# A change to a kernel

A Trainium2 kernel in raw Bass. Each change is traced through the code before it is run; then its result is given, and at the end why.

## The inputs

From the reference program:

~~~python
D_MODEL = 1024
BATCH = 1
SEQ = 256
DEPTH = 1
MIX_WIDTH = D_MODEL
N_MLSTM_HEADS = 4
MLSTM_HEAD_DIM = 128
MLSTM_WIDTH = N_MLSTM_HEADS * MLSTM_HEAD_DIM
N_SB_HEADS = 8
SB_HEAD_DIM = 64
SB_WIDTH = N_SB_HEADS * SB_HEAD_DIM
CONV_WIDTH = 4
MLSTM_CHUNK = 128
SB_BLOCK = 128
PROJ_WIDTH = 4 * MLSTM_WIDTH + 2 * N_MLSTM_HEADS + 3 * SB_WIDTH
PROJ_SPLITS = (2 * MLSTM_WIDTH, 3 * MLSTM_WIDTH, 4 * MLSTM_WIDTH,
               4 * MLSTM_WIDTH + N_MLSTM_HEADS, 4 * MLSTM_WIDTH + 2 * N_MLSTM_HEADS)
MEM_TOKENS = 256
N_XATTN_HEADS = 4
XATTN_HEAD_DIM = D_MODEL // N_XATTN_HEADS
PEER_HEADS = 8
PEER_N_KEYS = 128
PEER_N_EXPERTS = PEER_N_KEYS * PEER_N_KEYS
PEER_TOPK = 16
PEER_QUERY_DIM = 256
PEER_HALF = PEER_QUERY_DIM // 2
PEER_CHUNK = 128
EPS = 1e-6
DEPTH_2 = 2
N_META = 16
D_CONV = 512
CONV_A_WIDTH = 3
DN_HEADS = 4
DN_HEAD_DIM = 128
DN_DIM = DN_HEADS * DN_HEAD_DIM
DN_CONV_WIDTH = 4
DN_CHUNK = 64
D_MIX = D_CONV + DN_DIM
SWA_HEADS = 16
SWA_KV_HEADS = 4
def setup_inputs(seed=0):
    out = dict(first_inputs(seed))
    for name, value in second_inputs(seed + 1).items():
        if name != "x":
            out[name + "_2"] = value
    return out
def setup_inputs(seed=0):
    import zlib
    import numpy as np
    out = dict(_drawn_inputs(seed))
    spreads = {}
    factors = {'conv_b': 2.932,
     'igate_b': 64.0,
     'mlstm_norm_g': 3.519,
     'sb_norm_g': 3.438,
     'xattn_norm_g': 8.0,
     'mem_norm_g': 8.0,
     'ffn_norm_g': 7.608,
     'dn_norm_w_2': 3.315,
     'swa_q_norm_w_2': 8.0,
     'swa_k_norm_w_2': 8.0,
     'swa_sinks_2': 8.0}
    for name, (base, spread) in spreads.items():
        noise = np.random.default_rng([zlib.crc32(name.encode()), seed]).standard_normal(out[name].shape)
        drawn = base * np.exp(spread * noise) if base else spread * noise
        out[name] = __import__('jax').numpy.asarray(drawn.astype(out[name].dtype))
    for name, factor in factors.items():
        out[name] = (out[name] * factor).astype(out[name].dtype)
    return out
~~~

## The kernel

This version passes the check below. Parts that the changes do not touch are left out, as marked.

~~~python
from contextlib import ExitStack
import numpy as np
import concourse.bass as bass
from concourse import mybir
F32 = mybir.dt.float32
F32R = mybir.dt.float32r
U32 = mybir.dt.uint32
ALU = mybir.AluOpType
ACT = mybir.ActivationFunctionType
AX = mybir.AxisListType
P = 128
T1 = 256
T2 = 272
D = 1024
NC = 8
EPS = 1e-6
NEG = -1.0e30
LOWEST = -3.0e38
NSLOT = 4
SLOTW = 2048
CHUNKS = [(0, 16), (16, 128), (144, 128)]
LEVELS = [1, 2, 4, 8, 16, 32, 64]
VEC = [("mix_g", 8), ("xat_g", 8), ("mem_g", 8), ("ffn_g", 8), ("fin_g", 8), ("conv_w", 32), ("conv_b", 8),
       ("ml_g", 4), ("sb_g", 4), ("an0", 8), ("an1", 8), ("fn0", 8), ("fn1", 8), ("conv_a", 12), ("dn_conv", 48),
       ("dn_g", 1), ("sq_g", 1), ("sk_g", 1), ("sinks", 16), ("fc0", 66), ("fc1", 66),
# ... lines 26 to 32 stand in the diff
        out[name] = (at, n)
        at += n
    return out, at
VCOL, NVEC = columns(VEC)
CCOL, NCON = columns(CON)
# ... lines 38 to 44 stand in the diff
        self.name, self.sem, self.n, self.items, self.seen = name, sem, 0, [], {}
    def wait(self, toks):
        for t in toks:
            if t is None:
                continue
            if isinstance(t, list):
                self.wait(t)
                continue
            sem, v = t
            if self.seen.get(sem.name, 0) < v:
                self.seen[sem.name] = v
                self.items.append(("wait", sem, v))
    def op(self, fn, *toks):
        self.wait(toks)
        self.n += 1
        self.items.append(("op", fn, self.sem, 1))
        return (self.sem, self.n)
    def quiet(self, fn):
        self.items.append(("op", fn, None, 0))
    def dma(self, fn, sem, *toks):
        self.wait(toks)
        self.items.append(("op", fn, sem, 16))
    def run(self, eng):
        for it in self.items:
            if it[0] == "wait":
                eng.wait_ge(it[1], it[2])
            else:
                ins = it[1](eng)
                if it[2] is not None:
                    ins.then_inc(it[2], it[3])
class Ring:
    def __init__(self, bufs):
        self.bufs, self.marks, self.busy, self.i = bufs, [[] for _ in bufs], [False] * len(bufs), 0
    def get(self):
        free = [(self.i + n) % len(self.bufs) for n in range(len(self.bufs))]
        free = [k for k in free if not self.busy[k]]
        assert free, "all buffers are in use"
        k = free[0]
        self.i = k + 1
        self.busy[k] = True
        return k, self.bufs[k], self.marks[k]
    def idle(self):
        return not all(self.busy)
    def free(self, k, *toks):
        self.busy[k] = False
        self.marks[k] = list(toks)
def interleave(gens, depth):
    live, todo = [], list(gens)
    while live or todo:
        if todo and len(live) < depth:
            live.append(todo.pop(0))
        for g in list(live):
            try:
                next(g)
            except StopIteration:
                live.remove(g)
def together(main, side, every):
    n, live = 0, True
    for _ in main:
        n += 1
        if live and n % every == 0:
            live = next(side, None) is not None
    for _ in side:
        pass
def pipelined(gens, depth):
    live, todo = [], list(gens)
    while live or todo:
        if todo and len(live) < depth:
            live.append(todo.pop(0))
        for g in list(live):
            try:
                next(g)
            except StopIteration:
                live.remove(g)
        yield
def build(nc, d):
    top = ExitStack()
    with top:
        def sbuf(ctx, name, shape, dt=F32):
            return ctx.enter_context(nc.sbuf_tensor(name, shape, dt))
        def sem(name):
            return top.enter_context(nc.semaphore(name))
        V = Queue("vector", sem("s_v"))
        A = Queue("scalar", sem("s_a"))
        G = Queue("gpsimd", sem("s_g"))
        PE = Queue("tensor", sem("s_pe"))
        SP = Queue("sync", None)
        def barrier():
            marks = [(q.sem, q.n) for q in (V, A, G, PE) if q.n]
            for q in (V, A, G, PE):
                q.wait(marks)
        con = sbuf(top, "con", [P, NCON])
        vec = sbuf(top, "vec", [P, NVEC])
        gates1 = sbuf(top, "gates1", [P, 8, 8])
        gates2 = sbuf(top, "gates2", [P, 8, 8])
        xT = sbuf(top, "xT", [P, NC, T2])
        XR = xT[:, :, 16:T2]
        sqT = sbuf(top, "sqT", [P, NC, T2])
        rsb = sbuf(top, "rsb", [P, T2])
        slabs = sbuf(top, "slabs", [P, NSLOT, SLOTW])
        first = top.enter_context(ExitStack())
        hT = sbuf(first, "hT", [P, NC, T1])
        banks = [top.enter_context(nc.psum_tensor(f"bank{i}", [P, 512], F32)) for i in range(8)]
        PM = Ring(banks[0:2])
        PA = Ring(banks[2:8])
        def C(name, lo=0, hi=None):
            at, n = CCOL[name]
            return con[:, at + lo:at + (n if hi is None else hi)]
        def vcol(name, i, np_=P):
            at, _ = VCOL[name]
            return vec[0:np_, at + i:at + i + 1]
        ident = C("ident")
        s_in = sem("s_in")
        s_x = sem("s_x")
        s_meta = sem("s_meta")
# ... lines 160 to 165 left out
        INP = (s_in, 64)
        XIN = (s_x, 16)
        slab_sem = [sem(f"s_slab{i}") for i in range(NSLOT)]
        order = [(name, i) for name, n, _, _, _ in STREAM for i in range(n)]
        place = {key: n for n, key in enumerate(order)}
        shape = {name: (kc, f) for name, _, kc, f, _ in STREAM}
# ... lines 172 to 175 left out
        def load_slabs(upto):
            while issued[0] < min(upto, len(order)):
# ... lines 178 to 185 left out
                SP.dma(go, slab_sem[s], released.get(n - NSLOT))
# ... lines 187 to 226 left out
        def mm(out, pairs, *toks, first=True, last=True):
            PE.wait(toks)
            n = len(pairs)
            for k, pr in enumerate(pairs):
                o = pr[2] if len(pr) > 2 else out
                def go(e, o=o, l=pr[0], r=pr[1], a=(first and k == 0), b=(last and k == n - 1)):
                    return e.matmul(o, l, r, start=a, stop=b, skip_group_check=True)
                if k < n - 1:
                    PE.quiet(go)
            return PE.op(go)
        def tr(out, in_, np_, *toks):
            return PE.op(lambda e: e.transpose(out, in_, ident[0:np_, 0:np_]), *toks)
        def act(out, in_, func, *toks, bias=0.0, scale=1.0, accum=None):
            def go(e):
                if accum is not None:
                    return e.activation(out, in_, func, bias=bias, scale=scale, accum_out=accum)
                return e.activation(out, in_, func, bias=bias, scale=scale)
            return A.op(go, *toks)
        def copyA(out, in_, *toks):
            return act(out, in_, ACT.Copy, *toks)
        def copyV(out, in_, *toks):
            return V.op(lambda e: e.tensor_copy(out, in_), *toks)
        def tt(out, a, b, op, *toks, q=None):
            return (q or V).op(lambda e: e.tensor_tensor(out, a, b, op), *toks)
        def ts(out, a, s1, op0, *toks, s2=None, op1=None):
            if op1 is None:
                return V.op(lambda e: e.tensor_scalar(out, a, s1, None, op0), *toks)
            return V.op(lambda e: e.tensor_scalar(out, a, s1, s2, op0, op1), *toks)
        def stt(out, a, s, b, op0, op1, *toks):
            return V.op(lambda e: e.scalar_tensor_tensor(out=out, in0=a, scalar=s, in1=b, op0=op0, op1=op1), *toks)
        def scan(out, a, b, op0, op1, *toks):
            return V.op(lambda e: e.tensor_tensor_scan(out, a, b, 0.0, op0, op1), *toks)
        def recip(out, in_, *toks):
            return V.op(lambda e: e.reciprocal(out, in_), *toks)
        def rmax(out, in_, *toks):
            return V.op(lambda e: e.reduce_max(out, in_, AX.X), *toks)
        def rsum(out, in_, *toks):
            return V.op(lambda e: e.reduce_sum(out, in_, AX.X), *toks)
# ... lines 265 to 272 left out
        def rstd(out, ms, *toks):
            t = act(out, ms, ACT.Sqrt, *toks, bias=C("eps")[0:out.shape[0], :])
            return recip(out, out, t)
# ... lines 276 to 279 left out
        def norm(src, dst, g, T, ready, dst_free=(), eps_bank=PA):
            k, b, fr = eps_bank.get()
            PE.wait([fr])
# ... lines 283 to 294 left out
        def split(dst, c, src, *toks):
            hi, lo = dst
            t = copyA(hi[:, c, :], src, *toks)
            return tt(lo[:, c, :], src, hi[:, c, :].bitcast(F32), ALU.subtract, t)
        def proj(name, i, rhs, T, ready, evac, PM=PM, keep=False):
            w, ab, wt = terms(name, i)
            kc, f = shape[name]
            n = f // P
            for j in range(n):
                k, b, fr = PM.get()
                each_c = isinstance(ready, list) and len(ready) == kc
                PE.wait([wt, fr] if each_c else [wt, ready, fr])
                for c in range(kc):
                    m = mm(b[:, 0:T], [(w[p][:, c, j * P:(j + 1) * P], rhs[q][:, c, 0:T]) for p, q in ab],
                           ready[c] if each_c else None, first=(c == 0), last=(c == kc - 1))
                if j == n - 1:
                    terms_done(name, i, m)
                t = evac(j, b, m)
                if t is not None or not keep:
                    PM.free(k, t)
                yield k
        def proj_tok(name, i, lhs, blocks, ready, evac):
            w, ab, wt = terms(name, i)
            kc, f = shape[name]
            for n, (s, ln) in enumerate(blocks):
                k, b, fr = PM.get()
                m = mm(b[0:ln, 0:f], [(lhs[q][:, c, s:s + ln], w[p][:, c, 0:f]) for c in range(kc) for p, q in ab],
                       wt, ready, fr)
                if n == len(blocks) - 1:
                    terms_done(name, i, m)
                PM.free(k, evac(n, b, m))
                yield k
# ... lines 327 to 336 left out
        def all_steps(*gens):
            for g in gens:
                yield from g
        def drain(g):
            for _ in g:
                pass
# ... lines 343 to 365 left out
        with ExitStack() as ph:
# ... lines 367 to 378 left out
            hm = norm(XR, hT, "mix_g", T1, XIN)
# ... lines 380 to 382 left out
            def conv_evac(base):
                def go(j, b, m):
                    c = base + j
                    k, i, fr = preR.get()
                    t0 = copyA(pre[:, i, 3:3 + T1], b[:, 0:T1], m, fr)
# ... lines 388 to 397 left out
            for i in range(4):
                drain(proj("w_in", i, h1, T1, hm, conv_evac(2 * i)))
            v_ready = [None] * 4
# ... lines 401 to 406 left out
            for i in range(2):
                drain(proj_tok("w_in", 4 + i, h1, TB, hm, v_evac(i)))
# ... lines 409 to 414 left out
            for i in range(2):
                drain(proj("w_in", 6 + i, h1, T1, hm, o_evac(2 * i)))
            k, b, fr = PA.get()
            m1 = mm(b[0:4, 0:T1], [(gates1[:, c, 0:4], hT[:, c, 0:T1]) for c in range(NC)], hm, INP, fr)
            m2 = mm(b[0:4, T1:2 * T1], [(gates1[:, c, 4:8], hT[:, c, 0:T1]) for c in range(NC)])
            li, lf, Bc, cc, tmp, MR = (rows[:, i, :] for i in range(6))
            mrow = rows[:, 6:8, :]
            t1 = ts(li, b[0:4, 0:T1], vcol("ib", 0, 4), ALU.add, m1, m2, INP)
            t2 = ts(tmp, b[0:4, T1:2 * T1], vcol("fb", 0, 4), ALU.add, m2)
# ... lines 424 to 438 left out
            def mlstm(h):
                kb, bb, frb = PA.get()
# ... lines 441 to 443 left out
                PE.wait([qk_ready[h], qk_ready[4 + h], frS])
# ... lines 445 to 448 left out
                t0 = stt(ea[:, 0:T1], bb[:, 0:T1], ccol[:, 0, h:h + 1], C("nmi", 0, T1), ALU.add, ALU.add, mb, c_ready, fre)
                yield
                t1 = stt(ea[:, T1:384], bb[:, P:T1], ccol[:, 1, h:h + 1], C("nmi", T1, 384), ALU.add, ALU.add, mb)
                yield
                kx, ex, frx = t384.get()
# ... lines 454 to 462 left out
                PE.wait([tp, v_ready, frN])
# ... lines 464 to 478 left out
                tq = act(ea[:, 0:T1], ex[:, 0:T1], ACT.Square, t, mN)
# ... lines 480 to 507 left out
            s_mem = sem("s_mem")
# ... lines 509 to 522 left out
            def stick(h):
                p, lo = h // 2, 64 * (h % 2)
                hi = lo + 64
                kS, S, frS = PA.get()
                PE.wait([s_ready[("q", p)], s_ready[("k", p)], frS])
# ... lines 528 to 538 left out
                PE.wait([t, frC])
# ... lines 540 to 548 left out
                PE.wait([t, [s_ready[("v", i)] for i in range(4)], frO])
# ... lines 550 to 561 left out
                kz, sq, frz = t384.get()
# ... lines 563 to 578 left out
            for i in range(4):
                drain(proj("w_out", i, [mixed], T1, mix_ready, ev(2 * i)))
            barrier()
        with ExitStack() as ph:
            qT = sbuf(ph, "qT", [P, 8, T1])
            oT = sbuf(ph, "oT", [P, 8, T1])
            eb = Ring([sbuf(ph, f"eb{i}", [P, T1]) for i in range(8)])
            pT = Ring([sbuf(ph, f"pT{i}", [P, 2, T1]) for i in range(4)])
            st = sbuf(ph, "st", [P, 8, 4])
            hm = norm(XR, hT, "xat_g", T1, xm)
            q_ready = [None] * 8
# ... lines 590 to 594 left out
            for i in range(4):
                drain(proj("wq", i, h1, T1, hm, q_evac(2 * i)))
            o_ready = [None] * 8
            def xhead(h):
# ... lines 599 to 621 left out
                PE.wait([frT])
# ... lines 623 to 626 left out
                kp, pt, frp = pT.get()
# ... lines 628 to 642 left out
            for i in range(4):
                drain(proj("wo", i, [oT], T1, o_ready, ev(2 * i)))
            barrier()
        mid.close()
        with ExitStack() as ph:
# ... lines 648 to 658 left out
            s2 = sbuf(ph, "s2", [P, 2, 256])
# ... lines 660 to 667 left out
            s_sub = sem("s_sub")
            A.dma(lambda e: e.dma_start(sub[:, :, :], d["subT"][:, :, :]), s_sub)
            hm = norm(XR, hT, "ffn_g", T1, xm)
# ... lines 671 to 729 left out
            for h in range(8):
# ... lines 731 to 735 left out
                drain(proj("pq", h, h1, T1, hm, qp_evac))
                k, b, fr = PA.get()
                PE.wait([fr, (s_sub, 16)])
# ... lines 739 to 747 left out
                if h == 0:
                    token_major()
                    drain(choose(0, 0))
            NU, NV_ = 8, 7
            GRP = 8
# ... lines 753 to 756 left out
            s_u = [sem(f"s_u{i}") for i in range(NU)]
            s_w = [sem(f"s_w{i}") for i in range(NV_)]
# ... lines 759 to 772 left out
            for q in range(2 * P + LAG):
                if q < 2 * P:
# ... lines 775 to 784 left out
                    if e_ % GRP == GRP - 1:
                        gs = slice(g * GRP, (g + 1) * GRP)
# ... lines 787 to 790 left out
                if q >= LAG:
# ... lines 792 to 799 left out
                    PE.wait([t, (s_w[k], vcnt[k])])
# ... lines 801 to 821 left out
        HH = [sbuf(top, f"hh{q}", [P, NC, T2], F32R) for q in range(2)]
        WHL = Ring([sbuf(top, f"whl{i}", [P, 2, SLOTW], F32R) for i in range(3)])
        AB = [HH[0], HH[1]]
# ... lines 825 to 828 left out
        def norm2(g, ready, free=None):
            k, b, fr = PA.get()
            PE.wait([fr])
# ... lines 832 to 846 left out
        def ffn(l, hm, after):
            with ExitStack() as ph:
# ... lines 849 to 855 left out
                def up_evac(c):
                    def go(j, b, m):
                        if j == 0:
                            k, s, fr = R4.get()
                            t0 = copyA(gp[:, s, 2:2 + T2], b[:, 0:T2], m, fr)
# ... lines 861 to 865 left out
                def gated(c):
                    k, s, t, b, m, kb = held[c]
# ... lines 868 to 872 left out
                for c in range(22):
# ... lines 874 to 878 left out
                    kb = next(steps)
                    held[c] += (kb,)
                    drain(steps)
# ... lines 882 to 884 left out
                for c in range(8):
                    name = f"dn{l}"
                    k, b, fr = PA.get()
                    for half in range(2):
                        w, ab, wt = terms(name, 2 * c + half)
                        pairs = [(w[p][:, q, :], actT[r][:, 11 * half + q, :]) for q in range(11) for p, r in ab]
                        PE.wait([wt, a_ready[11 * half:11 * half + 11], fr])
# ... lines 892 to 894 left out
                hm = norm2(after, out) if after else None
                barrier()
                return out, hm
        hm = norm2("an0", xm)
        with ExitStack() as ph:
# ... lines 900 to 933 left out
            def conv2_evac(base):
                def go(j, b, m):
                    c = base + j
                    k, i, fr = preR.get()
                    t0 = copyA(pre[:, i, 3:3 + T2], b[:, 0:T2], m, fr)
# ... lines 939 to 966 left out
            k2, b2, fr2 = PA.get()
            m1 = mm(b[0:4, 0:T2], [(gates2[:, c, 0:4], sqT[:, c, :]) for c in range(NC)], hm, fr)
            m2 = mm(b2[0:4, 0:T2], [(gates2[:, c, 4:8], sqT[:, c, :]) for c in range(NC)], fr2)
            hm = hm + [m2]
# ... lines 971 to 993 left out
            def unit(base, scale, q, sq):
                t = [act(sq[:, h, :], qkv[:, base + h, :], ACT.Square, qkv_ready[base + h]) for h in range(4)]
                yield
                kb, b, frb = PA.get()
# ... lines 998 to 1002 left out
                for h in range(4):
                    kb, b, frb = PA.get()
# ... lines 1005 to 1009 left out
            def chunk(ci, marks, tk, tv, tb):
# ... lines 1011 to 1015 left out
                X, XT = X4[:, 0, :, :], X4[:, 1, :, :]
# ... lines 1017 to 1028 left out
                kb, b, frb = PA.get()
                PE.wait([tk, frb])
                m = each([(qkv[:, 4 + h, w], kbt[:, h, w], b[0:ln, h * ln:h * ln + ln]) for h in range(4)])
                yield
                kb2, b2, frb2 = PA.get()
                PE.wait([qkv_ready[0:8], frb2])
                m2 = each([(qkv[:, 4 + h, w], qkv[:, h, w], b2[0:ln, h * ln:h * ln + ln]) for h in range(4)])
# ... lines 1036 to 1043 left out
                tg = {0: tt(Q4[:, 0, :, :], A4[:, :, :], wide(lv[0:ln, 0, 0:ln]), ALU.mult, ta_)}
# ... lines 1045 to 1048 left out
                kb, b, frb = PA.get()
                PE.wait([frb, t])
# ... lines 1051 to 1056 left out
                for l in nl[1:]:
                    kb, b, frb = PA.get()
                    PE.wait([frb, t, tg[l]])
# ... lines 1060 to 1069 left out
                    kb, b, frb = PA.get()
                    PE.wait([frb, ty])
                    m = each([(Y4[:, h, :], XT[:, h, :], b[0:ln, h * ln:h * ln + ln]) for h in range(4)])
                    if more:
                        kb2, b2, frb2 = PA.get()
                        PE.wait([frb2])
                        m2 = each([(XT[:, h, :], Y4[:, h, :], b2[0:ln, h * ln:h * ln + ln]) for h in range(4)])
                        m = m2
                        yield
                        t2 = tt(X, X, heads(b2), ALU.subtract, m2)
# ... lines 1080 to 1085 left out
                kb, b, frb = PA.get()
                PE.wait([frb, tv])
# ... lines 1088 to 1090 left out
                if ci < 2:
                    kb2, b2, frb2 = PA.get()
                    PE.wait([frb2])
# ... lines 1094 to 1103 left out
            def delta():
                yield from pipelined([unit(0, float(128 ** -0.5), 0, bbt), unit(4, 1.0, 1, kbe)], 2)
                tb, tx = [None] * 4, [None] * 4
                for h in range(4):
                    kb, b, frb = PA.get()
                    m = mm(b[:, 0:T2], [(C("sel", h * P, h * P + P)[0:4, :], bd)], td, frb)
                    yield
                    tb[h] = copyA(bbt[:, h, :], b[:, 0:T2], m)
                    tx[h] = act(ebT[:, h, :], b[:, 0:T2], ACT.Exp, tb[h])
                    PA.free(kb, tx[h])
                while qkv_ready[11] is None:
                    yield
                tk, tv = [None] * 4, [None] * 4
                for h in range(4):
                    kb, b, frb = PA.get()
                    m = mm(b[:, 0:T2], [(C("sel", h * P, h * P + P)[0:4, :], be)], tbeta, frb)
                    yield
                    tk[h] = tt(kbt[:, h, :], qkv[:, 4 + h, :], b[:, 0:T2], ALU.mult, m, qkv_ready[4 + h])
                    v_ = qkv[:, 8 + h, :]
                    tv[h] = tt(v_, v_, b[:, 0:T2], ALU.mult, qkv_ready[8 + h])
                    PA.free(kb, tv[h])
                tke = tt(kbe[:, :, :], kbt[:, :, :], ebT[:, :, :], ALU.mult, tk, tx, q=G)
                marks = {}
                yield from pipelined([chunk(ci, marks, tk, tv, tb) for ci in (1, 2, 0)], 3)
                qe = qkv[:, 0:4, :]
                tqe = tt(qe, qe, ebT[:, :, :], ALU.mult, [mk[3] for mk in marks.values()], q=G)
                tS, last_o, last_v = None, None, marks[2]
                for ci, (s, ln) in enumerate(CHUNKS):
                    w = slice(s, s + ln)
                    mk = marks[ci]
                    R = Vb[ci]
                    t = mk
                    if ci:
                        kb, b, frb = PA.get()
                        PE.wait([tS, tke, frb])
                        m = each([(kbe[:, h, w], St[:, h, :], b[0:ln, h * P:h * P + P]) for h in range(4)])
                        yield
                        t = tt(R, Vb[ci][:, :, :], b[0:ln, :].rearrange("p (h i) -> p h i", h=4), ALU.subtract, m, mk)
                        PA.free(kb, t)
                    kb, b, frb = PA.get()
                    PE.wait([t, mk, frb])
                    m = each([(XX[ci][:, 1, h, :], R[:, h, :], b[0:ln, h * P:h * P + P]) for h in range(4)])
                    yield
                    tv_ = copyA(Vn[0:ln, :, :], b[0:ln, :].rearrange("p (h i) -> p h i", h=4), m, last_v)
                    PA.free(kb, tv_)
                    yield
                    if ci < 2:
                        kc, bc, frc = PA.get()
                        PE.wait([tv_, frc, mk])
                        mS = each([(Kd[ci][:, h, :], Vn[0:ln, h, :], bc[:, h * P:h * P + P]) for h in range(4)])
                    kb, b, frb = PA.get()
                    PE.wait([tv_, tqe, frb, mk])
                    for h in range(4):
# ... lines 1157 to 1159 left out
                        m = mm(b[:, h * ln:h * ln + ln], pr)
                    last_v = m
                    yield
                    if ci == 0:
                        tS = copyV(St[:, :, :], bc[:, :].rearrange("p (h i) -> p h i", h=4), mS, marks[2])
                    elif ci == 1:
                        tS = [stt(St[:, h, :], St[:, h, :], ebT[:, h, s + ln - 1:s + ln], bc[:, h * P:h * P + P],
                                  ALU.mult, ALU.add, mS, m) for h in range(4)]
                    if ci < 2:
                        PA.free(kc, tS)
                    last_o = copyA(kbt[:, :, w], b[:, 0:4 * ln].rearrange("p (h i) -> p h i", h=4), m, tke)
                    PA.free(kb, last_o)
                    yield
                t = act(kbe[:, :, :], kbt[:, :, :], ACT.Square, last_o)
                yield
                kb, b, frb = PA.get()
                m = mm(b[0:4, 0:T2], [(C("selc", 4 * h, 4 * h + 4), kbe[:, h, :]) for h in range(4)], t, frb)
                yield
                r4 = nrm[:, 0, :]
                t = act(r4, b[0:4, 0:T2], ACT.Sqrt, m, bias=C("eps")[0:4, :], scale=1.0 / 128)
                yield
                t = recip(r4, r4, t)
                PA.free(kb, t)
                yield
                for h in range(4):
                    kb, b, frb = PA.get()
                    m = mm(b[:, 0:T2], [(C("sel", h * P, h * P + P)[0:4, :], r4)], t, frb)
                    yield
                    o_ = kbt[:, h, :]
                    u = stt(o_, o_, vcol("dn_g", 0), b[:, 0:T2], ALU.mult, ALU.mult, m)
                    PA.free(kb, u)
                    mix_ready[4 + h] = tt(mixed[:, 4 + h, :], o_, mixed[:, 4 + h, :], ALU.mult, u, z_ready[h])
            for i in range(4):
                drain(proj("w_in2", i, AB, T2, hm, conv2_evac(2 * i)))
            together(delta(),
                     all_steps(*[proj("w_in2", 4 + i, AB, T2, hm, conv2_evac(8 + 2 * i)) for i in range(2)],
                               *[proj("w_in2", 6 + i, AB, T2, hm, z_evac(2 * i)) for i in range(2)],
                               *[proj("w_in2", 8 + i, AB, T2, hm, gate_evac(2 * i)) for i in range(6)]), 3)
            done = (PE.sem, PE.n)
            mr = [split(AB, c, mixed[:, c, :], mix_ready[c], done) for c in range(NC)]
            xm = [None] * 8
            ev = add_x(T2, xm)
            for i in range(4):
                drain(proj("w_out2", i, AB, T2, mr, ev(2 * i)))
            hm = norm2("fn0", xm, mr)
            barrier()
        xm, hm = ffn(0, hm, "an1")
        with ExitStack() as ph:
            qT = sbuf(ph, "qT2", [P, 8, T2])
            kT = sbuf(ph, "kT2", [P, 4, T2])
# ... lines 1210 to 1307 stand in the diff
                drain(proj("so", i, AB, T2, mr, ev(2 * i)))
            hm = norm2("fn1", xm, mr)
            barrier()
        xm, _ = ffn(1, hm, None)
        s_out = sem("s_out")
        for c in range(NC):
            SP.dma(lambda e, c=c: e.dma_start(d["outT"][c * P:c * P + P, :], xT[:, c, 16:T2]), s_out, xm[c])
        SP.wait([(s_out, 16 * NC)])
        block = top.enter_context(nc.Block())
        @block.sync
        def _(e):
            SP.run(e)
        @block.vector
        def _(e):
            V.run(e)
        @block.scalar
        def _(e):
            A.run(e)
        @block.gpsimd
        def _(e):
            G.run(e)
        @block.tensor
        def _(e):
            PE.run(e)
def constants():
    c = np.zeros((P, NCON), np.float32)
    def put(name, a):
        at, n = CCOL[name]
        c[0:a.shape[0], at:at + n] = a
    i = np.arange(P)
    put("ident", np.eye(P))
    put("o1024", np.full((P, P), 1.0 / 1024))
    put("o128", np.full((P, P), 1.0 / 128))
    put("bd64", (i[:, None] // 64 == i[None, :] // 64) / 64.0)
    put("ltri", (i[:, None] >= i[None, :]) * 1.0)
    put("ones", np.ones((P, P)))
    z = np.zeros((P, P))
    inc = np.where(i[:, None] <= i[None, :], 0.0, NEG)
    stc = np.where(i[:, None] < i[None, :], 0.0, NEG)
    put("nmi", np.concatenate([inc, z, inc], 1))
    put("nms", np.concatenate([stc, z, stc], 1))
    put("iota", np.broadcast_to(np.arange(16.0), (P, 16)))
    sel = np.zeros((4, 4, P))
    for h in range(4):
        sel[h, h, :] = 1.0
    put("sel", sel.reshape(4, 512))
    lv = [((i[None, :] // (2 * q) == i[:, None] // (2 * q)) & (i[None, :] // q % 2 == 1) & (i[:, None] // q % 2 == 0)) * 1.0
          for q in LEVELS]
    put("lvl", np.concatenate(lv, 1))
    m16 = np.zeros((P, 16))
    cur = np.where(i[None, :] <= i[:, None], 0.0, NEG)
    prev = np.where(i[None, :] > i[:, None], 0.0, NEG)
    put("mb1", np.concatenate([m16, prev, cur], 1))
    put("mb0", np.concatenate([m16, cur], 1))
    put("mbm", cur[0:16, 0:16])
# ... lines 1363 to 1368 stand in the diff
def cols_of(a):
    a = a.reshape(a.shape[0] // P, P, -1)
    return a.transpose(1, 0, 2).reshape(P, -1)
def kernel(**inputs):
    import concourse.bacc as _bacc
    from concourse.bass_utils import run_bass_kernel_spmd as _run
# ... lines 1375 to 1380 stand in the diff
        vec[0:x.shape[0], at:at + n] = x
    for name, src in (("mix_g", "mix_norm_g"), ("xat_g", "xattn_norm_g"), ("mem_g", "mem_norm_g"), ("ffn_g", "ffn_norm_g"),
                      ("conv_b", "conv_b"), ("ml_g", "mlstm_norm_g"), ("sb_g", "sb_norm_g"), ("dn_g", "dn_norm_w_2")):
        put(name, cols_of(a[src][0]))
    put("fin_g", cols_of(a["final_norm_g"]))
    put("conv_w", cols_of(a["conv_w"][0].T))
    for l in range(2):
        put(f"an{l}", cols_of(a["attn_norm_w_2"][l]))
        put(f"fn{l}", cols_of(a["ffn_norm_w_2"][l]))
        put(f"fc{l}", cols_of(a["ffn_conv_w_2"][l].T))
    put("conv_a", cols_of(a["conv_a_w_2"][0].T))
    put("dn_conv", cols_of(a["dn_conv_w_2"][0].T))
    put("sq_g", cols_of(np.concatenate([a["swa_q_norm_w_2"][0]] * 2)))
    put("sk_g", cols_of(np.concatenate([a["swa_k_norm_w_2"][0]] * 2)))
    put("sinks", np.broadcast_to(a["swa_sinks_2"][0], (P, 16)))
    put("ib", a["igate_b"][0][:, None])
    put("fb", a["fgate_b"][0][:, None])
    put("alog", a["dn_a_log_2"][0][:, None])
    put("dtb", a["dn_dt_bias_2"][0][:, None])
    arr["vec"] = vec
    w = a["w_in"][0]
    arr["gates1"] = np.ascontiguousarray(w[:, 2048:2056].reshape(8, P, 8).transpose(1, 0, 2))
    w2 = a["mix_w_in_2"][0]
    arr["gates2"] = np.ascontiguousarray(w2[:, 3584:3592].reshape(8, P, 8).transpose(1, 0, 2))
    arr["xT"] = np.ascontiguousarray(a["x"][0].T)
    arr["memT"] = np.ascontiguousarray(a["mem"][0].T)
    arr["metaT"] = np.ascontiguousarray(a["meta_tokens_2"].T)
    arr["subT"] = np.ascontiguousarray(a["peer_subkeys"][0].reshape(16, P, P).transpose(2, 0, 1))
    arr["u"] = np.ascontiguousarray(a["peer_u"][0])
    arr["v"] = np.ascontiguousarray(a["peer_v"][0])
    def twice(x):
        return np.repeat(x.reshape(D, 4, 1, 64), 2, axis=2).reshape(D, 512)
    def paired(x):
        return x.reshape(D, 2, 22, P).transpose(0, 2, 1, 3).reshape(D, 5632)
    def by_chunk(x):
        return x[:, [0, 2, 1], :].reshape(D, 3, 4, P).transpose(0, 2, 1, 3).reshape(D, 1536)
    def by_halves(x):
        return x.reshape(2, 11 * P, 8, P).transpose(1, 2, 0, 3).reshape(11 * P, 2048)
    src = {"w_in": np.concatenate([w[:, :2048], w[:, 2056:]], 1), "wkv": a["xattn_wkv"][0], "w_out": a["w_out"][0],
           "wq": a["xattn_wq"][0], "wo": a["xattn_wo"][0], "pq": a["peer_wq"][0],
           "w_in2": np.concatenate([w2[:, 1536:3584], by_chunk(w2[:, 0:1536].reshape(D, 3, 512))], 1),
           "w_out2": a["mix_w_out_2"][0], "up0": paired(a["ffn_w_up_2"][0]), "dn0": by_halves(a["ffn_w_down_2"][0]),
           "sq": a["swa_wq_2"][0], "sk": twice(a["swa_wk_2"][0]), "sv": twice(a["swa_wv_2"][0]), "so": a["swa_wo_2"][0],
           "up1": paired(a["ffn_w_up_2"][1]), "dn1": by_halves(a["ffn_w_down_2"][1])}
    for name, n, kc, f, _ in STREAM:
        arr[name] = pack(src[name], n, kc, f)
    nc = _bacc.Bacc("TRN2", target_bir_lowering=False, num_devices=1)
    arrays, d = {}, {}
    for name, x in arr.items():
        arrays[f"in_{name}"] = x
        d[name] = nc.dram_tensor(f"in_{name}", x.shape, mybir.dt.from_np(x.dtype), kind="ExternalInput").ap()
# ... lines 1432 to 1434 left out
    return np.ascontiguousarray(r.results[0]["out_T"].T).reshape(1, T1, D)
~~~

## The check

Each version is built for the chip and then run in the instruction-level simulator with its race detector on. The run must end, and the outputs must be finite and agree with the reference within bounds. A version can fail by a data race, a semaphore race, a deadlock, NaN or inf, wrong values, a read of memory that it has not written, or a refusal by the build. The simulator fills memory that was never written with NaN and refuses most reads of bytes that still belong to an earlier tile.

## Change 1, to the kernel above

~~~diff
--- before.py
+++ after.py
@@ -26,7 +26,7 @@
        ("ib", 1), ("fb", 1), ("alog", 1), ("dtb", 1)]
 CON = [("ident", 128), ("o1024", 128), ("o128", 128), ("bd64", 128), ("ltri", 128), ("ones", 128),
        ("nmi", 384), ("nms", 384), ("iota", 16), ("sel", 512), ("lvl", 7 * 128), ("mb1", 272), ("mb0", 144),
-       ("mbm", 16), ("one272", 272), ("eps", 1), ("selc", 16)]
+       ("mbm", 16), ("one272", 272), ("eps", 1), ("selc", 16), ("selq", 128)]
 def columns(layout):
     at, out = 0, {}
     for name, n in layout:
@@ -38,7 +38,7 @@
 STREAM = [("w_in", 14, 8, 256, False), ("wkv", 8, 8, 256, False), ("w_out", 4, 8, 256, False),
           ("wq", 4, 8, 256, False), ("wo", 4, 8, 256, False), ("pq", 8, 8, 256, False),
           ("w_in2", 14, 8, 256, True), ("w_out2", 4, 8, 256, True), ("up0", 22, 8, 256, True), ("dn0", 16, 11, 128, True),
-          ("sv", 2, 8, 256, True), ("sk", 2, 8, 256, True), ("sq", 4, 8, 256, True), ("so", 4, 8, 256, True),
+          ("sk", 2, 8, 256, True), ("sq", 4, 8, 256, True), ("sv", 2, 8, 256, True), ("so", 4, 8, 256, True),
           ("up1", 22, 8, 256, True), ("dn1", 16, 11, 128, True)]
 class Queue:
     def __init__(self, name, sem):
@@ -1210,98 +1210,190 @@
             vt = sbuf(ph, "vt2", [P, 3, 512])
             oT = sqT
             gq = sbuf(ph, "gq", [P, 1])
-            tq = Ring([sbuf(ph, f"tw{i}", [P, T2]) for i in range(2)])
-            pb_ = Ring([sbuf(ph, f"pb{i}", [P, T2]) for i in range(7)])
-            pt_ = Ring([sbuf(ph, f"pt{i}", [P, 3, P]) for i in range(7)])
-            st = sbuf(ph, "st2", [P, 16, 3, 6])
+            tq = Ring([sbuf(ph, f"tw{i}", [P, T2]) for i in range(3)])
+            pb_ = Ring([sbuf(ph, f"pb{i}", [P, 2, T2]) for i in range(5)])
+            pt_ = Ring([sbuf(ph, f"pt{i}", [P, 6, P]) for i in range(5)])
+            st = sbuf(ph, "st2", [P, 8, 2, 7, 2])
+            p0 = sbuf(ph, "p0", [16, 16, 16])
+            pt0 = sbuf(ph, "ptm", [16, 16, 16])
+            st0 = sbuf(ph, "st0", [16, 6, 16])
+            nq = sbuf(ph, "nq", [16, T2])
+            nk_ = sbuf(ph, "nk", [4, T2])
+            selb = sbuf(ph, "selb", [16, 8 * P])
+            s_selb = sem("s_selb")
+            A.dma(lambda e: e.dma_start(selb[:, :], d["selb"][:, :]), s_selb)
             tg = ts(gq[:, :], vcol("sq_g", 0), 0.125, ALU.mult)
             q_ready, k_ready, v_ready = [None] * 8, [None] * 4, [None] * 6
-            def qk_evac(buf, base, gcol, mark):
+            def raw_evac(buf, base, row, n, sel, mark):
                 def go(j, b, m):
                     c = base + j
                     k, sq, fr = tq.get()
-                    t0 = copyV(buf[:, c, :], b[:, 0:T2], m)
+                    t0 = mark[c] = copyV(buf[:, c, :], b[:, 0:T2], m)
                     t = act(sq[:, :], b[:, 0:T2], ACT.Square, m, t0, fr)
-                    kb, b2, frb = PA.get()
-                    m2 = mm(b2[:, 0:T2], [(C("bd64"), sq[:, :])], t, frb)
-                    t2 = rstd(sq[:, :], b2[:, 0:T2], m2)
-                    PA.free(kb, t2)
-                    mark[c] = stt(buf[:, c, :], buf[:, c, :], gcol, sq[:, :], ALU.mult, ALU.mult, t2, t0, tg)
-                    tq.free(k, mark[c])
-                    return [t0, t]
+                    m2 = mm(row, [(sel(c), sq[:, :])], t, first=(c == 0), last=(c == n - 1))
+                    tq.free(k, m2)
+                    row_done[n] = m2
+                    return t
                 return go
+            row_done = {}
+            def scaled(buf, n, rows_, bank, back, gcol, mark, scale):
+                t = act(rows_, bank[1][0:rows_.shape[0], 0:T2], ACT.Sqrt, row_done[n],
+                        bias=C("eps")[0:rows_.shape[0], :], scale=scale)
+                PA.free(bank[0], t)
+                yield
+                t = recip(rows_, rows_, t)
+                yield
+                for c in range(n):
+                    kb, b, frb = PA.get()
+                    m = mm(b[:, 0:T2], [(back(c), rows_)], t, frb, (s_selb, 16))
+                    yield
+                    mark[c] = stt(buf[:, c, :], buf[:, c, :], gcol, b[:, 0:T2], ALU.mult, ALU.mult, m, mark[c], tg)
+                    PA.free(kb, mark[c])
             def v_evac2(half):
                 def go(n, b, m):
                     ln = CHUNKS[n][1]
                     v_ready[3 * half + n] = copyA(vt[0:ln, n, half * 256:half * 256 + 256], b[0:ln, 0:256], m)
                     return v_ready[3 * half + n]
                 return go
+            kbank, qbank = PA.get(), PA.get()
+            PE.wait([kbank[2], qbank[2]])
             for i in range(2):
-                drain(proj_tok("sv", i, AB, CHUNKS, hm, v_evac2(i)))
-            for i in range(2):
-                drain(proj("sk", i, AB, T2, hm, qk_evac(kT, 2 * i, vcol("sk_g", 0), k_ready)))
+                drain(proj("sk", i, AB, T2, hm,
+                           raw_evac(kT, 2 * i, kbank[1][0:4, 0:T2], 4, lambda c: C("selc", 4 * c, 4 * c + 4), k_ready)))
+            together(all_steps(*[proj("sq", i, AB, T2, hm,
+                                      raw_evac(qT, 2 * i, qbank[1][0:16, 0:T2], 8,
+                                               lambda c: C("selq", 16 * c, 16 * c + 16), q_ready)) for i in range(4)]),
+                     scaled(kT, 4, nk_[:, :], kbank, lambda c: C("sel", c * P, c * P + P)[0:4, :], vcol("sk_g", 0), k_ready,
+                            1.0 / 128), 1)
+            together(scaled(qT, 8, nq[:, :], qbank, lambda c: selb[:, c * P:c * P + P], gq[:, 0:1], q_ready, 1.0 / 64),
+                     all_steps(*[proj_tok("sv", i, AB, CHUNKS, hm, v_evac2(i)) for i in range(2)]), 1)
+            PB = Ring(banks)
+            PB.marks = PM.marks + PA.marks
             o_ready = {}
-            KEYS = [(16, [0], "mbm"), (144, [0, 1], "mb0"), (272, [0, 1, 2], "mb1")]
-            def attend(h, n):
-                c, lo, g = h // 2, 64 * (h % 2), h // 4
-                hi = lo + 64
-                s0, ln = CHUNKS[n]
+            sinks = vec[:, VCOL["sinks"][0]:VCOL["sinks"][0] + 16]
+            def meta():
+                kb, b, frb = PB.get()
+                PE.wait([frb, q_ready, k_ready])
+                for h in range(16):
+                    lo = 64 * (h % 2)
+                    m = mm(b[0:16, 16 * h:16 * h + 16], [(qT[lo:lo + 64, h // 2, 0:16], kT[lo:lo + 64, h // 4, 0:16])])
+                yield
+                s = [st0[:, i, :] for i in range(6)]
+                def along(x):
+                    return x.unsqueeze(2).to_broadcast([16, 16, 16])
+                t = tt(p0[:, :, :], b[0:16, 0:256].rearrange("p (h j) -> p h j", h=16),
+                       C("mbm")[0:16, :].unsqueeze(1).to_broadcast([16, 16, 16]), ALU.add, m)
+                PB.free(kb, t)
+                yield
+                t = rmax(s[0], p0[:, :, :], t)
+                t = tt(s[1], s[0], sinks[0:16, :], ALU.max, t)
+                yield
+                u = tt(s[2], sinks[0:16, :], s[1], ALU.subtract, t)
+                t = tt(p0[:, :, :], p0[:, :, :], along(s[1]), ALU.subtract, t)
+                yield
+                u = act(s[2], s[2], ACT.Exp, u)
+                t = act(p0[:, :, :], p0[:, :, :], ACT.Exp, t)
+                yield
+                t = rsum(s[3], p0[:, :, :], t)
+                t = tt(s[4], s[3], s[2], ALU.add, t, u)
+                yield
+                t = recip(s[5], s[4], t)
+                yield
+                t = tt(p0[:, :, :], p0[:, :, :], along(s[5]), ALU.mult, t)
+                yield
+                kb, b, frb = PB.get()
+                PE.wait([frb, t])
+                for h in range(16):
+                    m = tr(b[0:16, 16 * h:16 * h + 16], p0[:, h, :], 16)
+                yield
+                t = copyA(pt0[:, :, :], b[0:16, 0:256].rearrange("p (h j) -> p h j", h=16), m)
+                PB.free(kb, t)
+                yield
+                kb, b, frb = PB.get()
+                PE.wait([frb, t, v_ready])
+                for h in range(16):
+                    g = h // 4
+                    m = mm(b[:, 16 * h:16 * h + 16], [(vt[0:16, 0, g * P:g * P + P], pt0[:, h, :])])
+                yield
+                v4 = b[:, 0:256].rearrange("p (c i t) -> p c i t", c=8, i=2)
+                for i in range(2):
+                    lo = 64 * i
+                    t = copyA(oT[lo:lo + 64, :, 0:16], v4[lo:lo + 64, :, i, :], m)
+                PB.free(kb, t)
+                for c in range(8):
+                    o_ready[(c, 0)] = t
+            KEYS = {1: (144, [1], "mb0"), 2: (272, [1, 2], "mb1")}
+            def pair(c, n):
+                g = c // 2
+                s0 = CHUNKS[n][0]
                 nk, parts, mask = KEYS[n]
-                s = st[0:ln, h, n, :]
-                snk = vcol("sinks", h, ln)
-                while q_ready[c] is None:
-                    yield
-                kb, b, frb = PA.get()
-                m = mm(b[0:ln, 0:nk], [(qT[lo:hi, c, s0:s0 + ln], kT[lo:hi, g, 0:nk])], q_ready[c], k_ready[g], frb)
-                yield
+                s = [st[:, c, n - 1, i, :] for i in range(7)]
+                snk = sinks[:, 2 * c:2 * c + 2]
                 kp, p, frp = pb_.get()
-                t = tt(p[0:ln, 0:nk], b[0:ln, 0:nk], C(mask)[0:ln, :], ALU.add, m, frp)
-                PA.free(kb, t)
-                yield
-                t = rmax(s[:, 0:1], p[0:ln, 0:nk], t)
-                yield
-                t = ts(s[:, 1:2], s[:, 0:1], snk, ALU.max, t, s2=-1.0, op1=ALU.mult)
-                yield
-                t1 = act(s[:, 2:3], snk, ACT.Exp, t, bias=s[:, 1:2])
-                yield
-                t2 = act(p[0:ln, 0:nk], p[0:ln, 0:nk], ACT.Exp, t, bias=s[:, 1:2], accum=s[:, 3:4])
-                yield
-                t = tt(s[:, 4:5], s[:, 2:3], s[:, 3:4], ALU.add, t1, t2)
-                yield
-                t = recip(s[:, 5:6], s[:, 4:5], t)
-                yield
-                t = ts(p[0:ln, 0:nk], p[0:ln, 0:nk], s[:, 5:6], ALU.mult, t)
-                yield
-                kt, bt, frt = PA.get()
-                for q in parts:
-                    a, kl = CHUNKS[q]
-                    m = tr(bt[0:kl, q * P:q * P + ln], p[0:ln, a:a + kl], ln, t, frt)
-                pb_.free(kp, m)
+                sb = []
+                for i in range(2):
+                    lo = 64 * i
+                    kb, b, frb = PB.get()
+                    m = mm(b[:, 0:nk], [(qT[lo:lo + 64, c, s0:s0 + P], kT[lo:lo + 64, g, 0:nk])], q_ready[c], k_ready[g], frb)
+                    sb.append((kb, b, m))
+                yield
+                t = []
+                for i, (kb, b, m) in enumerate(sb):
+                    t.append(tt(p[:, i, 0:nk], b[:, 0:nk], C(mask), ALU.add, m, frp))
+                    PB.free(kb, t[i])
+                yield
+                t = rmax(s[0], p[:, :, 0:nk], t)
+                yield
+                t = tt(s[1], s[0], snk, ALU.max, t)
+                u = tt(s[2], snk, s[1], ALU.subtract, t)
+                t = ts(s[1], s[1], -1.0, ALU.mult, t)
+                yield
+                t = [act(p[:, i, 0:nk], p[:, i, 0:nk], ACT.Exp, t, bias=s[1][:, i:i + 1], accum=s[4][:, i:i + 1])
+                     for i in range(2)]
+                t.append(act(s[3], s[2], ACT.Exp, u))
+                yield
+                t = tt(s[5], s[3], s[4], ALU.add, t)
+                t = recip(s[6], s[5], t)
+                yield
+                t = tt(p[:, :, 0:nk], p[:, :, 0:nk], s[6].unsqueeze(2).to_broadcast([P, 2, nk]), ALU.mult, t)
+                yield
+                km, bm, frm = PB.get()
+                kt, bt, frt = PB.get()
+                PE.wait([t, frm, frt])
+                np_ = len(parts)
+                for i in range(2):
+                    for q in parts:
+                        a = CHUNKS[q][0]
+                        at = (np_ * i + q - 1) * P
+                        m = tr(bt[:, at:at + P], p[:, i, a:a + P], P)
+                for i in range(2):
+                    m2 = tr(bm[0:16, i * P:i * P + P], p[:, i, 0:16], P)
+                pb_.free(kp, m2)
+                yield
                 kx, pt, frx = pt_.get()
-                t = copyA(pt[0:16, 0, 0:ln], bt[0:16, 0:ln], m, frx)
-                yield
-                tt_ = t
-                if len(parts) > 1:
-                    src = bt[:, P:P * len(parts)].rearrange("p (q i) -> p q i", i=P)
-                    tt_ = copyA(pt[:, 1:len(parts), :], src, m, frx)
-                PA.free(kt, t, tt_)
-                yield
-                ko, bo, fro = PA.get()
-                m = mm(bo[:, 0:ln], [(vt[0:CHUNKS[q][1], q, g * P:g * P + P], pt[0:CHUNKS[q][1], q, 0:ln]) for q in parts],
-                       t, tt_, v_ready, fro)
+                t = copyA(pt[:, 0:2 * np_, :].rearrange("p a i -> p (a i)"), bt[:, 0:2 * np_ * P], m, frx)
+                PB.free(kt, t)
+                t2 = copyV(pt[0:16, 4:6, :].rearrange("p a i -> p (a i)"), bm[0:16, 0:2 * P], m2, frx)
+                PB.free(km, t2)
+                yield
+                ko, bo, fro = PB.get()
+                PE.wait([t, t2, v_ready, fro])
+                gs = slice(g * P, g * P + P)
+                for i in range(2):
+                    m = mm(bo[:, i * P:i * P + P],
+                           [(vt[:, q, gs], pt[:, np_ * i + q - 1, :]) for q in parts] + [(vt[0:16, 0, gs], pt[0:16, 4 + i, :])])
                 pt_.free(kx, m)
                 yield
-                t = copyV(oT[lo:hi, c, s0:s0 + ln], bo[lo:hi, 0:ln], m)
-                PA.free(ko, t)
-                yield
-                o_ready[(h, n)] = t
-            qside = all_steps(*[proj("sq", i, AB, T2, hm, qk_evac(qT, 2 * i, gq[:, 0:1], q_ready)) for i in range(4)])
-            next(qside)
-            next(qside)
-            together(pipelined([attend(h, n) for h in range(16) for n in range(3)], 5), qside, 8)
+                cp = copyA if n == 2 else copyV
+                for i in range(2):
+                    lo = 64 * i
+                    t = cp(oT[lo:lo + 64, c, s0:s0 + P], bo[lo:lo + 64, i * P:i * P + P], m)
+                PB.free(ko, t)
+                o_ready[(c, n)] = t
+            drain(pipelined([meta()] + [pair(c, n) for c in range(8) for n in (1, 2)], 3))
+            PM.marks, PA.marks = PB.marks[0:2], PB.marks[2:8]
             done = (PE.sem, PE.n)
-            mr = [split(AB, c, oT[:, c, :], [o_ready[(2 * c + i, n)] for i in range(2) for n in range(3)], done)
-                  for c in range(NC)]
+            mr = [split(AB, c, oT[:, c, :], [o_ready[(c, n)] for n in range(3)], done) for c in range(NC)]
             xm = [None] * 8
             ev = add_x(T2, xm)
             for i in range(4):
@@ -1363,6 +1455,10 @@
     put("one272", np.ones((P, 272)))
     put("eps", np.full((P, 1), EPS))
     put("selc", np.broadcast_to(np.eye(4).reshape(1, 16), (P, 16)))
+    sq = np.zeros((P, 8, 16))
+    for q in range(8):
+        sq[0:64, q, 2 * q] = sq[64:P, q, 2 * q + 1] = 1.0
+    put("selq", sq.reshape(P, 128))
     return c
 def pack(w, n, kc, f):
     return np.ascontiguousarray(w.reshape(kc, P, n, f).transpose(2, 1, 0, 3).reshape(n, P, kc * f))
@@ -1375,6 +1471,10 @@
     a = {k: np.asarray(v) for k, v in inputs.items()}
     arr = {}
     arr["con"] = constants()
+    sb = np.zeros((16, 8, 2, 64), np.float32)
+    for h in range(16):
+        sb[h, h // 2, h % 2, :] = 1.0
+    arr["selb"] = sb.reshape(16, 1024)
     vec = np.zeros((P, NVEC), np.float32)
     def put(name, x):
         at, n = VCOL[name]
~~~

### Trace

1. The diff, in its order.
 - `CON` gains `selq` (128 columns).
 - `STREAM` becomes `sk`, `sq`, `sv`, `so`.
 - In the attention phase: rings `tq` 3, `pb_` 5 of [P,2,T2], `pt_` 5 of [P,6,P]. New buffers are `p0`, `pt0`, `st0`, `nq`, `nk_`, `selb`, with semaphore `s_selb`.
 - `raw_evac` and `scaled` replace `qk_evac`. Two PA banks are held as `kbank` and `qbank`.
 - `PB` is a ring over all eight banks. `meta()` handles chunk 0, and `pair(c, n)` handles two heads for chunks 1 and 2.
 - Host side: `selq` and `arr["selb"]`.

2. Slab order. The code consumes `sk` 0..1, then `sq` 0..3, then `sv` 0..1, then `so`. In the second `together` only the side generator streams weights. `order` is built from `STREAM`, so place and use agree.

3. `selb` bytes. `A.dma(... selb ...)` adds 16 to `s_selb`. It follows the barrier at the end of `ffn(0)` on the A queue, so older readers of that space are finished. `scaled` passes `(s_selb, 16)` to every `mm`, so PE reads only after the load. `arr["selb"]` is (16, 1024), matching [16, 8*P]. The array is inserted in `arr`, which the dram loop walks, so `d["selb"]` exists.

4. Do the norm rows accumulate correctly? For k, c=0 has start=True, c=1..2 have neither flag, and c=3 has stop. The target is `kbank[0:4, 0:272]`, and the projection uses PM banks. The Trainium skill's PSUM page says a first matmul clears bits over its own bank only, so the open group survives. `qbank` likewise runs c=0..7. Each K head is stored twice in 128 partitions, so scale 1/128 gives the mean over 64. For q, `selq` sends the halves to rows 2c and 2c+1, with scale 1/64. Going back, `selb` row h is one in block h//2, half h%2. The indices meet.

5. Is a row bank read early? `scaled` reads `row_done[n]` when first advanced. The k projections are drained first, so `row_done[4]` is c=3; the q ones are complete before the second `together`, so `row_done[8]` is c=7. Sqrt waits on it and `PA.free` carries the Sqrt token. `together` treats a bare `yield` as None, so `live` goes False after one trip and the side is drained later. That costs overlap only.

6. `tq` slots. The slot is written by the Square after `fr`, read by the row matmul after `t`, and freed with `m2`. The fourth use waits for the first `m2`. The projection bank is read by V, then by ACT waiting on `t0`. No two engines overlap there.

7. Ring handover. `PB.marks = PM.marks + PA.marks` matches banks 0..1 and 2..7. All banks are free by then: `scaled` frees both held banks and the `sv` generator is drained. Afterwards marks are split back. Depth 3 holds at most two banks per pair: two scores, then `km`/`kt`, then `ko`. Six of eight is an upper bound, so the assert holds. Every waited token is made earlier in program order, hence no cycle.

8. `pair(0,1)`: nk=144, mask `mb0` (144 columns), parts [1]. Transposes go to at=0 and 128, source 16:144. `pair(4,2)`: nk=272, parts [1,2], at=0,128,256,384, exactly 512 columns. The last, `pair(7,2)`, uses g=3, `vt` columns 384:512. `pt` slots are np_*i+q-1 = 0..3, plus 4+i for meta tokens. `bm[0:16, 0:256]` supplies slots 4 and 5. Every byte of `pt` read by the value matmuls is written. Those matmuls wait for `t`, `t2` and all six `v_ready`. The accumulation for i=0 ends before i=1 clears the bits.

9. Vector chain in `pair`. `u` reads `s[1]`, then `ts` overwrites `s[1]` waiting only on the earlier max. Can the write precede the read? The Trainium skill's VectorE page describes an in-order engine whose next op cannot issue until the pipe empties. Its warning concerns read-after-write, and this is write-after-read. Each read-after-write here has its token: `u` waits the max, the Exp waits the negation, recip waits the add. The add waits a list with both accumulating Exps and the sink Exp.

10. `p` reuse. `pb_.free(kp, m2)`: `m2` is the last transpose, later on PE than the `bt` ones, and the TensorE page states that matmuls complete in program order. `pt_.free(kx, m)` likewise. `oT` copies are on one engine, so the last token covers both.

11. `meta()` values. The scores fill 16 blocks of 16 columns, 256 in all. Max, subtraction, Exp, sum plus exp(sink-max), reciprocal and product are each linked. `(c i t)` with h=2c+i picks block h, and partitions lo:lo+64 match the duplicated value head. `o_ready[(c,0)]` is set for all c; `pair` sets (c,1) and (c,2). The final `split` finds all 24 keys.

12. `meta()` bank. The loop alternates `lo` = 0 and 64 with K=64, all writing `b[0:16, ...]` of one bank with nothing between them. The PSUM page says different row tiles may not write one bank at once, and records a collision for such writes of four or more columns. Here each has 16. The blocks are disjoint in bytes, and PE queue order covers start and end, but not this overlap. In `pair` the two halves use different banks. On silicon this is a real hazard. Whether the instruction-level check models overlap of two row tiles on one queue is not settled by any printed line. This stays open.

13. Space in bytes per partition. Top-level printed buffers: about 15236 + 1340 + 512 + 17408 + 1088 + 32768 + 17408 + 49152 = 134912. Phase: 8704 + 4352 + 6144 + 4 + 3264 + 10880 + 15360 + 896 + 1024 + 1024 + 384 + 1088 + 1088 + 4096 = 58308. Together 193220, well under about 208 KiB. Other phases grow by 512.

14. Operands. No DMA or GpSimd touches PSUM; each vector op has at most one PSUM input; SBUF input pairs start at partition 0. PSUM writes are by PE in fp32. No operand breaks a stated rule.

15. Weighing. Indices, tokens, ring handover and space all close. The one open place is the meta score loop of step 12, which would surface as a bank conflict if the check models concurrent row tiles. A byte-level race test sees disjoint columns issued by one in-order queue. The riskiest access otherwise is the joined ring's first reuse of `kbank` and `qbank`, closed by `PA.free(bank[0], t)` and `PB.marks`. The forecast leans to a pass, with a bank conflict as the main alternative.

Verdict before the run: it passes the check (chance of passing: 62 in 100).

### Result

The version failed with a data race.

~~~text
PsumBankConflict: PSUM bank conflict (core 0): PE WRITE(bank0) and the earlier PE WRITE(bank0) both use PSUM bank 0, partitions 0-31, and nothing orders them: the earlier instruction is PE instruction #4698 and engine PE is only synchronized with PE instructions through #4697. PSUM collision: two Tensor Engine matmuls from different row tiles (stationary operands at SBUF partitions 0 and 64, tiling mode 64x32) write the same PSUM bank quadrant (partitions 0-15 and 0-15) without ordering. The PE array runs different row tiles of one tiling mode concurrently; on trn2 this is NRT error 1004 (PSUM_COLLISION) at 4 or more fp32 columns per matmul and silently wrong sums at 1-2 columns.
Prior Instruction I-14049 :  PE Matmult wait:S[s_v]>=1436 out=[dt.float32@bank0_set:[[512, 16], [1, 16]]] in=[dt.float32@kT2_set:[[1088, 64], [1, 16]], dt.float32@qT2_set:[[2176, 64], [1, 16]]] start_tensor_calc=True stop_tensor_calc=True tile_size=(64, 32) tile_position=(0, 0)  update:S[s_pe]++1
Current Instruction I-14050 :  PE Matmult out=[dt.float32@bank0_set+16:[[512, 16], [1, 16]]] in=[dt.float32@kT2_set+69632:[[1088, 64], [1, 16]], dt.float32@qT2_set+139264:[[2176, 64], [1, 16]]] start_tensor_calc=True stop_tensor_calc=True tile_size=(64, 32) tile_position=(64, 0)  update:S[s_pe]++1
~~~

## Trying a fix

Step 12 of the trace found this fault. The message's 64x32 tiles at partitions 0 and 64, instructions #4697 and #4698, are the `lo` = 0 and 64 turns of `meta()`'s score loop, both into `bank0`, 16 columns each. A repair must give each row tile its own bank. `pair` already does, so no other printed loop of the change needs it.

~~~diff
--- before.py
+++ after.py
@@ -1273,16 +1273,19 @@
             sinks = vec[:, VCOL["sinks"][0]:VCOL["sinks"][0] + 16]
             def meta():
-                kb, b, frb = PB.get()
-                PE.wait([frb, q_ready, k_ready])
+                sb = [PB.get() for _ in range(2)]
+                PE.wait([sb[0][2], sb[1][2], q_ready, k_ready])
                 for h in range(16):
-                    lo = 64 * (h % 2)
-                    m = mm(b[0:16, 16 * h:16 * h + 16], [(qT[lo:lo + 64, h // 2, 0:16], kT[lo:lo + 64, h // 4, 0:16])])
+                    lo, at = 64 * (h % 2), 16 * (h // 2)
+                    m = mm(sb[h % 2][1][0:16, at:at + 16], [(qT[lo:lo + 64, h // 2, 0:16], kT[lo:lo + 64, h // 4, 0:16])])
                 yield
                 s = [st0[:, i, :] for i in range(6)]
                 def along(x):
                     return x.unsqueeze(2).to_broadcast([16, 16, 16])
-                t = tt(p0[:, :, :], b[0:16, 0:256].rearrange("p (h j) -> p h j", h=16),
-                       C("mbm")[0:16, :].unsqueeze(1).to_broadcast([16, 16, 16]), ALU.add, m)
-                PB.free(kb, t)
+                p4 = p0[:, :, :].rearrange("p (c i) j -> p c i j", i=2)
+                t = []
+                for i, (kb, b, _) in enumerate(sb):
+                    t.append(tt(p4[:, :, i, :], b[0:16, 0:128].rearrange("p (c j) -> p c j", c=8),
+                                C("mbm")[0:16, :].unsqueeze(1).to_broadcast([16, 8, 16]), ALU.add, m))
+                    PB.free(kb, t[i])
                 yield
                 t = rmax(s[0], p0[:, :, :], t)
~~~

Even heads now write one bank and odd heads the other, so no bank sees two row tiles. Each add puts head 2c+i at `p0[:, 2c+i, :]`, and `rmax` waits for both adds. `meta` holds two banks and each of two pairs at most two, six of eight. The new risks are the strided `p4` view and a fault in the pairs that the early stop hid, perhaps the `s[1]` overwrite. Both look small. Chance of passing: 85 in 100.

The patched version passed the check.

The run confirms the cure: the two row tiles now write different banks, and the values agree; no chip ran it. It costs `meta()` a second bank and a second Vector add, and the even heads' add still waits for head 15's matmul, as the single add did. The cause's "instructions #4697 and #4698" is wrong for the two loop turns: #4698 is the earlier one, I-14049, while #4697 is the last PE instruction already ordered; the later turn is I-14050. Its "A repair must give each row tile its own bank" is too strong: a wait between matmuls from different row tiles would order them in one bank too.

## Why change 1 failed

The deciding rule is in the Trainium skill's PSUM page and in the message: different row tiles may not access one bank at the same time, and software must order them. The page's measurement is for one bank × quadrant, so a chip would be harmed; no chip run is shown. Before the change, `attend` took a bank from `PA` for each head and chunk, and freed it only with the Vector add that waited for that score matmul.

The trace in hindsight. Step 12 found the exact loop, rule and size, then left it open: "Whether the instruction-level check models overlap of two row tiles on one queue is not settled". Step 15 assumed that "A byte-level race test sees disjoint columns issued by one in-order queue". The check lists a data race and does not name bank conflicts; the run reported the conflict under that class, and the PSUM page guards by bank × quadrant, not by address. Two slices at partitions 0 and 64, one destination bank and no wait between them were enough to decide the case.

Step 14's "No operand breaks a stated rule" misses that rule too. Step 7's six of eight holds as an upper bound, and it still bounds the patched version. Step 9 rests write-after-read safety on DRAIN wording that the VectorE page qualifies: an op that is not held starts earlier. The page documents stale reads only for read-after-write, and the patched version passed with the `s[1]` overwrite unchanged.

To carry over. When matmuls of one tiling mode run on different row tiles, such as K=64 operands at partitions 0 and 64, check that no two of them write the same PSUM bank and quadrant without a wait or an explicit drain between them. Disjoint columns and PE issue order do not separate different row tiles.
